# A change to a kernel

A Trainium2 kernel in raw Bass. Each change is traced through the code before it is run; then its result is given, and at the end why.

## The inputs

From the reference program:

~~~python
D_MODEL = 1024
BATCH = 1
SEQ = 256
DEPTH = 2
DEC_BATCH = 1
DEC_SEQ = 256
PAST_LEN = 128
HEAD_DIM = 64
N_Q_HEADS = 8
N_KV_HEADS = 2
Q_PER_KV = N_Q_HEADS // N_KV_HEADS
ATTN_WIDTH = N_Q_HEADS * HEAD_DIM
KV_WIDTH = N_KV_HEADS * HEAD_DIM
WINDOW = 128
ATTN_BLOCK = 128
KEY_SPAN = ATTN_BLOCK + 2 * WINDOW
ROPE_THETA = 10000.0
SSD_HEADS = 16
SSD_HEAD_DIM = 64
SSD_WIDTH = SSD_HEADS * SSD_HEAD_DIM
SSD_GROUPS = 2
SSD_HEADS_PER_GROUP = SSD_HEADS // SSD_GROUPS
SSD_STATE = 128
SSD_CONV = 5
SSD_CHUNK = 128
XBC_WIDTH = SSD_WIDTH + 2 * SSD_GROUPS * SSD_STATE
MIX_WIDTH = ATTN_WIDTH + SSD_WIDTH
IN_PROJ_WIDTH = ATTN_WIDTH + 2 * KV_WIDTH + SSD_WIDTH + XBC_WIDTH + 2 * SSD_HEADS
D_FF = 2816
FFN_CONV = 3
DEEPNORM_ALPHA = (2 * DEPTH) ** 0.25
DEEPNORM_BETA = (8 * DEPTH) ** -0.25
EPS = 1e-5
MASK_VALUE = -1e30
kernel_name = "hymba_style_bidir_ssd_swa_encoder"
_drawn_inputs = setup_inputs
def setup_inputs(seed: int = 0) -> dict:
    key = jax.random.key(seed)
    ks = jax.random.split(key, 24)
    f32 = jnp.float32
    nrm = lambda k, shape: jax.random.normal(k, shape, dtype=f32)
    dt0 = jnp.exp(jax.random.uniform(ks[9], (DEPTH, 2, SSD_HEADS), dtype=f32,
                                     minval=math.log(1e-3), maxval=math.log(1e-1)))
    return {
        "x_prompt": nrm(ks[0], (BATCH, SEQ, D_MODEL)),
        "x_sample": nrm(ks[1], (DEC_BATCH, DEC_SEQ, D_MODEL)),
        "ln_in_g": 1.0 + 0.02 * nrm(ks[2], (D_MODEL,)),
        "ln_in_b": 0.02 * nrm(ks[3], (D_MODEL,)),
        "w_in": nrm(ks[4], (DEPTH, D_MODEL, IN_PROJ_WIDTH)) * D_MODEL ** -0.5,
        "attn_sink": 0.5 * nrm(ks[5], (DEPTH, N_Q_HEADS)),
        "ssd_conv_w": nrm(ks[6], (DEPTH, SSD_CONV, XBC_WIDTH)) * SSD_CONV ** -0.5,
        "ssd_conv_b": 0.02 * nrm(ks[7], (DEPTH, XBC_WIDTH)),
        "ssd_a_log": jnp.log(jax.random.uniform(ks[8], (DEPTH, 2, SSD_HEADS), dtype=f32, minval=1.0, maxval=16.0)),
        "ssd_dt_bias": dt0 + jnp.log(-jnp.expm1(-dt0)),
        "ssd_d": 1.0 + 0.02 * nrm(ks[10], (DEPTH, SSD_HEADS)),
        "ssd_norm_g": 1.0 + 0.02 * nrm(ks[11], (DEPTH, SSD_WIDTH)),
        "w_out": nrm(ks[12], (DEPTH, MIX_WIDTH, D_MODEL)) * (MIX_WIDTH ** -0.5 * DEEPNORM_BETA),
        "ln1_g": 1.0 + 0.02 * nrm(ks[13], (DEPTH, D_MODEL)),
        "ln1_b": 0.02 * nrm(ks[14], (DEPTH, D_MODEL)),
        "w_up": nrm(ks[15], (DEPTH, D_MODEL, 2 * D_FF)) * D_MODEL ** -0.5,
        "ffn_conv_w": nrm(ks[16], (DEPTH, FFN_CONV, D_FF)) * FFN_CONV ** -0.5,
        "ffn_conv_b": 0.02 * nrm(ks[17], (DEPTH, D_FF)),
        "w_down": nrm(ks[18], (DEPTH, D_FF, D_MODEL)) * (D_FF ** -0.5 * DEEPNORM_BETA),
        "ln2_g": 1.0 + 0.02 * nrm(ks[19], (DEPTH, D_MODEL)),
        "ln2_b": 0.02 * nrm(ks[20], (DEPTH, D_MODEL)),
    }
def setup_inputs(seed=0):
    import zlib
    import numpy as np
    out = dict(_drawn_inputs(seed))
    spreads = {}
    factors = {'attn_sink': 8.0,
     'ssd_conv_b': 4.431,
     'ssd_d': 8.0,
     'ssd_norm_g': 6.741,
     'ffn_conv_b': 8.0}
    for name, (base, spread) in spreads.items():
        noise = np.random.default_rng([zlib.crc32(name.encode()), seed]).standard_normal(out[name].shape)
        drawn = base * np.exp(spread * noise) if base else spread * noise
        out[name] = __import__('jax').numpy.asarray(drawn.astype(out[name].dtype))
    for name, factor in factors.items():
        out[name] = (out[name] * factor).astype(out[name].dtype)
    return out
~~~

## The kernel

This version passes the check below. Parts that the changes do not touch are left out, as marked.

~~~python
from contextlib import ExitStack
import functools
import numpy as np
import concourse.bass as bass
from concourse import mybir
F32 = mybir.dt.float32
F32R = mybir.dt.float32r
ALU = mybir.AluOpType
ACT = mybir.ActivationFunctionType
AX_X = mybir.AxisListType.X
P = 128
DEPTH, D_MODEL, SEQ, NSEQ = 2, 1024, 256, 2
TOK = NSEQ * SEQ
BLK = 128
NBLK = TOK // BLK
HEAD = 64
QPK = 4
SSD_HEADS, SSD_WIDTH, STATE = 16, 1024, 128
HPG = 8
D_FF = 2816
CT = D_MODEL // P
FT = D_FF // P
ALPHA = (2 * DEPTH) ** 0.25
EPS = 1e-5
MASK = -1e30
SCALE = HEAD ** -0.5
U_DT = 0
U_K, U_V, U_Q = 1, 2, 3
U_CONV = 7
N_CONV = 12
U_Z = U_CONV + N_CONV
U_OUT = 27
N_OUT = 12
U_UP = U_OUT + N_OUT
U_DOWN = U_UP + 2 * FT
UNITS = U_DOWN + FT
RING = 5
AHEAD = RING - 1
BY_DMA = range(11, 31)
SILU_POOL = range(1, 4)
SQ = 32
LAST = 3
FINAL = 4
PM = {}
PF = {}
def _columns(table, widths):
    at = 0
    for name, w in widths:
        table[name] = (at, at + w)
        at += w
    return at
PM_W = _columns(PM, [("conv_w", N_CONV * 5), ("conv_b", N_CONV), ("norm_g", CT), ("sink", 8),
                     ("a_log", 32), ("dt_bias", 32), ("d_col", CT)])
PF_W = _columns(PF, [("conv_w", FT * 3), ("conv_b", FT), ("ln1_g", CT), ("ln1_b", CT),
                     ("ln2_g", CT), ("ln2_b", CT)])
CN = {}
CN_W = _columns(CN, [("ident", P), ("eps", 1), ("ln_g", CT), ("ln_b", CT), ("upper", P), ("lower", P), ("after", P),
                     ("before", P), ("cos", SEQ), ("sin", SEQ),
                     ("delta", HPG), ("neg_low", 1), ("is_a", 1), ("is_b", 1), ("a_of", 2), ("b_of", 2), ("cap_fwd", P), ("cap_bwd", P), ("fold", 32)])
PAIRS = [(g, t) for g in range(2) for t in range(NBLK)]
PRODS = [(i, kind) for i in range(len(PAIRS)) for kind in ("fwd", "bwd", "off")]
CN_HEAD = CN["upper"][0]
ATTN = [(t, m) for t in range(NBLK) for m in range(2)]
A0 = 8
AV_AT = {A0 + 6: 0, A0 + 9: 1}
CB_AT = {12: (0, 1), 13: (2,), 15: (3,)}
TOP = float(np.finfo(np.float32).max)
def mixer_schedule():
    steps = []
    for n in range(U_OUT):
# ... lines 71 to 76 left out
        if U_Z <= n < U_OUT - 1:
            steps += [("SW", n - U_Z)]
        if 0 <= i < 8:
            steps += [("AS", i), ("AM", i)]
        if n - 1 - U_CONV in SILU_POOL:
            steps += [("SIL2", n - 1 - U_CONV)]
        if i == 8:
            steps += [("PT", 7), ("SIL2", n - 1 - U_CONV), ("XS", n - 1 - U_CONV)]
        j = n - 2 - U_CONV
        if n in CB_AT:
            steps += [("CB", c) for c in CB_AT[n]]
        if 4 <= j < N_CONV:
            steps += [("T", j)]
# ... lines 90 to 99 left out
        a = n - 19
        if a >= 1:
            steps += [("SF", a), ("SE", 3 * a + 2)]
        if 0 <= i < 8:
            steps += [("AX", i)]
        steps += [("SH" if n >= U_CONV else "S", n + AHEAD)]
        if n in (16, 17):
            steps += [("MV", 1 if n == 16 else 3)]
        steps += [("F", n)]
        if n == 5:
            steps += [("AA", 0), ("AO", 0), ("SM", 0)]
        if U_CONV <= n < U_Z:
            steps += [("F1", n), ("F2", n)]
        if 0 <= i < 8:
            steps += [("AD", i), ("AN", i)]
        if U_CONV <= n < U_Z:
            steps += [("F3", n)]
        if 1 <= i < 7:
            steps += [("PT", i - 1)]
        if 1 <= i < 8 and n - 1 - U_CONV not in SILU_POOL:
            steps += [("SIL2", n - 1 - U_CONV), ("XS", n - 1 - U_CONV)]
        if i == 7:
            steps += [("PT", i - 1)]
        if n == 15:
            steps += [("MV", 0)]
        if n == 18:
            steps += [("SE", 1), ("SF", 0)]
        if U_CONV <= n < U_Z:
            steps += [("SILU", n - U_CONV)]
            if n == 17:
                steps += [("SB", 0), ("SC", 0)]
            if not 0 <= i < 8:
                steps += [("SIL2", n - U_CONV)]
            if n == 18:
                steps += [("SE", 2)]
            if n - U_CONV >= 4 and i >= 8:
                steps += [("XS", n - U_CONV)]
            if n == 16:
                steps += [("MV", 2)]
            if n == U_Z - 1:
                steps += [("SL", n - 1 + AHEAD)]
        if a >= 0:
            if a >= 1:
                steps += [("SD", a - 1)]
            if a < 7:
# ... lines 145 to 173 left out
SCHED = mixer_schedule()
FIRST_BANK = 2
PAIR_BANK = (2, 0, 4, 6)
TP_BANKS = ((2, 3, 0, 1), (4, 5, 6, 7))
NORMS = 2 * DEPTH + 1
def unit_bank(n):
    return FIRST_BANK + n if n < 2 else n % 2
def trunk(nc, x_in, units, pm_d, pf_d, cn_d, gb_d, h_d, y_d):
    ctx = ExitStack()
    with ctx:
        def sb(name, shape, dt=F32):
            return ctx.enter_context(nc.sbuf_tensor(name, shape, dt))
        def sem(name):
            return ctx.enter_context(nc.semaphore(name))
        STEP = 2048
# ... lines 189 to 194 left out
        KB = 1024
        ARENA_KB = 106
# ... lines 197 to 212 left out
        less_sink = sb("less_sink", [P, 2 * QPK])
        def at(name, kb, shape, dtype=F32, start=None):
            return nc.alloc_sbuf_tensor_at(name, shape, dtype, offset=(base if start is None else start) + int(kb * KB))
        hb = at("hb", 0, [P, NBLK, D_MODEL], start=base_h)
        ha = at("ha", 0, [P, NBLK, D_MODEL])
        zs = at("zs", 0, [P, CT, TOK], start=base_h)
        bc = at("bc", 0, [P, 4, TOK])
        ropet = [at("ropet0", 0, [P, TOK]), at("ropet1", 2, [P, TOK])]
        own_w = at("own_w", 8, [P, 2, NBLK, P], F32R)
        off_w = at("off_w", 16, [P, 2, NBLK, P], F32R)
        qk = at("qk", 20, [P, 5, TOK])
        sqr = [at(f"sqr{n}", kb, [P, TOK]) for n, kb in enumerate((20, 22, 24, 26))]
        rms_sum = [at("rms_sum0", 28, [P, TOK]), at("rms_sum1", 30, [P, TOK])]
        rms_hi, rms_lo = at("rms_hi", 20, [P, TOK], F32R), at("rms_lo", 22, [P, TOK], F32R)
        v_tm = at("v_tm", 30, [P, NBLK, P])
        zt = at("zt", 32, [P, TOK])
        sc = [at("sc0", 34, [P, QPK, SEQ]), at("sc1", 38, [P, QPK, SEQ])]
        v_rep = at("v_rep", 0, [P, TOK // SQ, P], start=base_h)
        p_t = at("p_t", 90, [P, 2, SEQ // SQ, QPK, 2, SQ])
        cv = at("cv", 8, [P, 2, TOK], start=base_h)
        xsc = at("xsc", 12, [P, 2, TOK], start=base_h)
        ahi = at("ahi", 42, [P, N_OUT, TOK], F32R)
        alo = at("alo", 66, [P, N_OUT, TOK], F32R)
        xs_tm = at("xs_tm", 50, [P, NBLK, SSD_WIDTH])
        cb = at("cb", 74, [P, 2, 8, P])
        x_d = [at("x_d0", 82, [P, 4, TOK]), at("x_d1", 0, [P, 4, TOK])]
        heads = [at(f"heads{t}", kb, [P, HPG, P], F32R) for t, kb in enumerate((20, 24, 34, 38))]
        sp = at("sp", 90, [P, 8, 128])
        la_sides = at("la_sides", 100, [P, 8 * 64 + 16])
        ln_dt = at("ln_dt", 103, [P, 16, 2, 2, 8])
        own_hi = at("own_hi", 94, [P, TOK], F32R)
        own_z = at("own_z", 96, [P, TOK], F32R)
        off_hi = at("off_hi", 98, [P, 2, P], F32R)
        off_z = at("off_z", 99, [P, 2, P], F32R)
        e_fwd = [at("e_fwd0", 90, [P, HPG, P]), at("e_fwd1", 94, [P, HPG, P])]
        e_bwd = at("e_bwd", 98, [P, HPG, P])
        e_off = [at("e_off0", 28, [P, HPG, P]), at("e_off1", 102, [P, HPG, P])]
        hfm = at("hfm", 94, [P, CT, SEQ])
        gb = at("gb", 94, [P, 2, D_MODEL])
        junk = at("junk", 102, [P, D_MODEL])
        y1 = at("y1", 88, [P, D_MODEL])
        std = at("std", 92, [P, TOK])
        uhi = at("uhi", 0, [P, FT, TOK], F32R)
# ... lines 256 to 259 left out
        ps = ctx.enter_context(nc.psum_tensor("ps", [P, 8, 512], F32))
        def f(view):
            return view.bitcast(F32)
        def cst(name, lo=0, hi=None):
            a, b = CN[name]
            return cn[:, a + lo:(b if hi is None else a + hi)]
        def pmc(name, lo=0, hi=None):
            a, b = PM[name]
            return pm[:, a + lo:(b if hi is None else a + hi)]
        ident = cst("ident")
# ... lines 270 to 276 left out
        dt_copied, dt_abs, dt_exp = sem("dt_copied"), sem("dt_abs"), sem("dt_exp")
# ... lines 278 to 283 left out
        conv_tanh, silu_done = sem("conv_tanh"), sem("silu_done")
# ... lines 285 to 287 left out
        v_spread, tanh_raw = sem("v_spread"), sem("tanh_raw")
# ... lines 289 to 291 left out
        y_sum, gated = sem("y_sum"), sem("gated")
        as_const, as_full, as_max = sem("as_const"), sem("as_full"), sem("as_max")
        as_exp, as_den, as_norm = sem("as_exp"), sem("as_den"), sem("as_norm")
        pt_done, ah_done, al_done = sem("pt_done"), sem("ah_done"), sem("al_done")
        rms_sq, rms_pair, rms_mm, rms_std = sem("rms_sq"), sem("rms_pair"), sem("rms_mm"), sem("rms_std")
# ... lines 297 to 310 left out
        aux_use, aux_free, aux_counted = {}, [], {}
        def take(use, free, counted, key, releases, counts=True):
            use[key] = len(free)
            free.append(releases)
            if counts:
                counted[key] = len(counted) + 1
# ... lines 317 to 339 left out
        AUX_N = len(aux_counted)
        def aux_bank(key):
            return 6 + aux_use[key] % 2
        def wait_aux_free(eng, L, key):
            n = aux_use[key] - 2
            if n >= 0:
                for s, per, count in aux_free[n]:
                    eng.wait_ge(s, L * per + count)
        def wait_aux_full(eng, L, key):
            eng.wait_ge(aux_full, L * AUX_N + aux_counted[key])
        def unit(L, n):
            return L * UNITS + n
        def by_dma(m):
            return m < DEPTH * UNITS and m % UNITS in BY_DMA
        def splits(m):
            return sum(not by_dma(n) for n in range(m))
        def adds(m):
            return sum(by_dma(n) for n in range(m))
        def wait_split(eng, m):
            if by_dma(m):
                eng.wait_ge(low_added[m % RING], 16 * sum(by_dma(n) and n % RING == m % RING for n in range(m + 1)))
            else:
                eng.wait_ge(unit_split, splits(m + 1))
        def wait_high(eng, idx, s, j):
            eng.wait_ge(ln_hi, (idx * NSEQ + s) * 4 + j + 1)
        def wait_low(eng, idx, s, j):
            if idx == 0 and s == 0:
                eng.wait_ge(entry_low, j + 1)
            elif idx == 0:
                eng.wait_ge(h_low, j + 1)
            elif j < 2:
                eng.wait_ge(h_low, (idx * NSEQ + s) * 2 + j + 1)
            else:
                eng.wait_ge(h_lows, ((idx - 1) * NSEQ + s) * 2 + j - 1)
        def summed(idx, t):
            return idx * NBLK + max(idx - 1, 0) + t + 1 + (1 if idx and t == NBLK - 1 else 0)
        def transposed(s, c):
            return ps[:, TP_BANKS[s][c // 2], (c % 2) * SEQ:(c % 2 + 1) * SEQ]
        def pair_of(x, s, j):
            return x[:, 2 * j:2 * j + 2, token_cols(s)]
        def dt_raw(m):
            return raw[:, m % RING, 0:CT * 32].rearrange("p (c n) -> p c n", n=32)
        def dt_part(w, m, low):
            return w[:, m % RING, :].rearrange("p (c n) -> p c n", n=P)[:, :, 32 * low:32 * low + 32]
        def token_cols(s):
            return slice(s * SEQ, (s + 1) * SEQ)
        def valued(n):
            return ps[:, 4 + n % 4, 0:2 * QPK * SQ].rearrange("p (j t q) -> p j t q", j=QPK, q=SQ)
        def attended(x, n):
            b, a = divmod(n, 4)
            return x[:, 0:QPK, b * SEQ:(b + 1) * SEQ].rearrange("p j (t q) -> p j t q", t=2)[:, :, :, a * SQ:(a + 1) * SQ]
        def norm_columns(idx):
            if idx == 0:
                return cst("ln_g"), cst("ln_b")
            which = "ln1" if idx % 2 else "ln2"
            (g0, g1), (b0, b1) = PF[which + "_g"], PF[which + "_b"]
            return pf[:, g0:g1], pf[:, b0:b1]
        block = ctx.enter_context(nc.Block())
        @block.sync
        def _(sp_eng):
            def load(m):
                if m >= RING:
                    sp_eng.wait_ge(unit_used, m - RING + 1)
                if m % UNITS == U_DT:
                    sp_eng.dma_start(raw[:, m % RING, 0:CT * 32], units[m][:, 0:CT * 32]).then_inc(raw_loaded[m % RING], 16)
                else:
                    sp_eng.dma_start(raw[:, m % RING, :], units[m]).then_inc(raw_loaded[m % RING], 16)
            def load_gb(idx):
                sp_eng.dma_start(gb[:], gb_d[idx].unsqueeze(0).broadcast_to((P, 2, D_MODEL))).then_inc(gb_loaded, 16)
# ... lines 409 to 419 left out
            for L in range(DEPTH):
                for n in range(UNITS):
# ... lines 422 to 433 left out
                    if n == U_CONV + RING:
                        sp_eng.wait_ge(v_done, L + 1)
                        sp_eng.wait_ge(h_spilled, L * 16 + 16)
                        for a in range(P // SQ):
                            for q in range(BLK // SQ):
                                sp_eng.dma_start(v_rep[a * SQ:(a + 1) * SQ, q::BLK // SQ, :],
                                                 v_tm[q * SQ:(q + 1) * SQ, :, :]).then_inc(v_spread, 16)
                    if n == U_DOWN + RING + 1:
                        wait_low(sp_eng, 2 * L + 1, 1, 1)
# ... lines 443 to 453 left out
        def _(pool):
            def lows(idx):
                for s in range(NSEQ):
                    first = idx == 0 and s == 0
                    for j in () if idx == 0 and s else range(4) if first else (2, 3):
                        pool.wait_ge(ln_hi, (idx * NSEQ + s) * 4 + j + 1)
                        nc.gpsimd.tensor_tensor(pair_of(hlo, s, j), hfm[:, 2 * j:2 * j + 2, :], f(pair_of(hhi, s, j)),
                                                ALU.subtract).then_inc(entry_low if first else h_lows, 1)
            nc.gpsimd.memset(avg[:], 1.0 / D_MODEL).then_inc(avg_set, 1)
            for L in range(DEPTH):
                if L:
                    wait_low(pool, 2 * L, 1, 1)
                    wait_low(pool, 2 * L, 1, 3)
                else:
                    pool.wait_ge(x_loaded[1], 16)
                pool.dma_start(pm[:], pm_d[L]).then_inc(pm_loaded, 16)
                pool.dma_start(pf[:], pf_d[L]).then_inc(pf_loaded, 16)
                if L == 0:
                    lows(0)
                    pool.wait_ge(ln_normed, NBLK)
                nc.gpsimd.memset(ln_dt[:, :, :, 1, :], 0.0).then_inc(ln_zeroed, 1)
                nc.gpsimd.memset(la_sides[:, 512:528], 0.0).then_inc(ln_zeroed, 1)
                nc.gpsimd.memset(f(off_w[:]), 0.0).then_inc(off_zeroed, 1)
                pool.wait_ge(pm_loaded, L * 16 + 16)
                for what, i in SCHED:
                    if what in ("S", "SH") and by_dma(unit(L, i - 1)):
                        m = unit(L, i - 1)
                        pool.wait_ge(low_minus, adds(m + 1))
                        pool.dma_start(wlo[:, m % RING, :], units[m], accum_op=ALU.add).then_inc(low_added[m % RING], 16)
                    elif what == "AN":
                        pool.wait_ge(as_den, L * 8 + i + 1)
                        for kt in range(2):
                            keys = sc[i % 2][:, :, kt * P:(kt + 1) * P]
                            nc.gpsimd.tensor_tensor(keys, keys, ast[:, i % 2, 5, :].unsqueeze(2).broadcast_to((P, QPK, P)),
                                                    ALU.mult).then_inc(as_norm, 1)
                    elif what == "SIL2" and i in SILU_POOL:
                        pool.wait_ge(conv_tanh, L * N_CONV + i + 1)
                        pool.wait_ge(silu_done, L * N_CONV + i)
                        nc.gpsimd.tensor_tensor(bc[:, i, :], bc[:, i, :], cv[:, i % 2, :], ALU.mult).then_inc(silu_done, 1)
                    elif what == "XS":
                        if i == 8:
                            pool.wait_ge(cb_done, L * 8 + 8)
                        pool.wait_ge(silu_done, L * N_CONV + i + 1)
                        c = i - 4
                        nc.gpsimd.tensor_tensor(x_d[c // 4][:, c % 4, :], xsc[:, i % 2, :],
                                                pmc("d_col", c, c + 1).broadcast_to((P, TOK)), ALU.mult).then_inc(xd_done, 1)
                    elif what == "MV":
                        if i == 0:
                            pool.wait_ge(cum_done, L + 1)
                            pool.wait_ge(as_full, L * 8 + 8)
                        elif i == 2:
                            pool.wait_ge(pt_done, L * 8 + 7)
                        elif i == 3:
                            pool.wait_ge(pt_done, L * 8 + 8)
                        nc.gpsimd.tensor_tensor(heads[i][:],
                                                cum_a[:, i * P:(i + 1) * P].unsqueeze(1).broadcast_to((P, HPG, P)),
# ... lines 510 to 515 left out
        def _(act):
            A = nc.scalar.activation
            def split(m):
                if m < DEPTH * UNITS:
                    act.wait_ge(raw_loaded[m % RING], (m // RING) * 16 + 16)
                    if m % UNITS == U_DT:
                        A(dt_part(whi, m, 0), dt_raw(m), ACT.Copy).then_inc(unit_hi, 1)
                    else:
                        A(whi[:, m % RING, :], raw[:, m % RING, :], ACT.Copy).then_inc(unit_hi, 1)
                    if by_dma(m):
                        act.wait_ge(unit_hi, m + 1)
                        A(wlo[:, m % RING, :], f(whi[:, m % RING, :]), ACT.Copy, scale=-1.0).then_inc(low_minus, 1)
            def squares(idx, t):
                act.wait_ge(ln_mu, (idx - 1) * NBLK + t + 1)
                A(junk[:], hb[:, t, :], ACT.Square, bias=st[:, t, 1:2], accum_out=st[:, t, 2:3]).then_inc(ln_var, 1)
                act.wait_ge(ln_var, (idx - 1) * NBLK + t + 1)
                A(st[:, t, 3:4], st[:, t, 2:3], ACT.Sqrt, scale=1.0 / D_MODEL, bias=cst("eps")).then_inc(ln_std, 1)
            def root_first(t):
                act.wait_ge(ln_sum, t + 1)
                A(st[:, t, 3:4], st[:, t, 2:3], ACT.Sqrt, bias=cst("eps")).then_inc(ln_std, 1)
            def wide(idx, s, j):
                gam, bet = norm_columns(idx)
# ... lines 538 to 548 left out
            def high(idx, s, j):
                if j % 2:
                    act.wait_ge(fm_odd, (idx * NSEQ + s) * 4 + j + 1)
                else:
                    act.wait_ge(fm_even, (idx * NSEQ + s) * 4 + j + 2)
                A(pair_of(hhi, s, j), hfm[:, 2 * j:2 * j + 2, :], ACT.Copy).then_inc(ln_hi, 1)
            def highs(idx, s):
                wide(idx, s, 1)
                high(idx, s, 0)
                high(idx, s, 1)
                high(idx, s, 2)
                wide(idx, s, 3)
                high(idx, s, 3)
# ... lines 562 to 575 left out
            def root_table():
                A(spare[:], cst("eps"), ACT.Sqrt).then_inc(ln_table, 1)
            act.wait_ge(cn_head, 16)
            root_table()
# ... lines 580 to 590 left out
            act.wait_ge(avg_set, 1)
            A(avg_r[:], avg[:], ACT.Copy).then_inc(as_const, 1)
            for L in range(DEPTH):
                act.wait_ge(pm_loaded, L * 16 + 16)
                for what, i in SCHED:
                    if what in ("S", "SH"):
                        split(unit(L, i))
                    elif what == "E" and i == U_DT:
                        act.wait_ge(unit_used, L * UNITS + i + 1)
                        A(zt[0:64, :], ps[0:64, unit_bank(i), :], ACT.Copy).then_inc(dt_copied, 1)
                    elif what == "E" and U_CONV <= i < U_Z:
                        j = i - U_CONV
                        act.wait_ge(unit_used, L * UNITS + i + 1)
                        if j >= 2:
                            act.wait_ge(silu_done, L * N_CONV + j - 1)
                        elif j == 0:
                            act.wait_ge(h_spilled, L * 16 + 16)
                        A(cv[:, j % 2, :], ps[:, i % 2, :], ACT.Identity, scale=pmc("conv_w", 5 * j + 2, 5 * j + 3),
                          bias=pmc("conv_b", j, j + 1)).then_inc(conv_center, 1)
                    elif what == "E" and i < U_Z:
                        m = i - U_K
                        act.wait_ge(unit_used, L * UNITS + i + 1)
                        if i != U_V:
                            n = 0 if i == U_K else i - U_Q + 1
                            if n >= 2:
                                act.wait_ge(rope_done, L * 5 + n - 1)
                            for q in range(4):
                                A(ropet[n % 2][32 * q:32 * q + 32, :], ps[32 * (q ^ 1):32 * (q ^ 1) + 32, unit_bank(i), :],
                                  ACT.Copy).then_inc(rope_swapped, 1)
                        else:
                            wait_aux_full(act, L, ("DTT", 0))
                        dst = zt[:] if i == U_V else qk[:, 4 if i == U_K else i - U_Q, :]
                        A(dst, ps[:, unit_bank(i), :], ACT.Copy).then_inc(proj_copied, 1)
                    elif what == "E":
                        c = i - U_Z
                        act.wait_ge(unit_used, L * UNITS + i + 1)
                        if c >= 1:
                            act.wait_ge(zs_done, L * CT + c)
                        A(zt[:], ps[:, i % 2, :], ACT.Tanh, scale=0.5).then_inc(tanh_done, 1)
                    elif what == "SILU":
                        act.wait_ge(conv_taps, L * 4 * N_CONV + 4 * i + 4)
                        if i == 0:
                            act.wait_ge(rope_done, L * 5 + 5)
                        if i >= 6:
                            wait_aux_full(act, L, ("T", i - 2))
                            act.wait_ge(xd_done, L * 8 + i - 5)
                        dst = bc[:, i, :] if i < 4 else xsc[:, i % 2, :]
                        if i in SILU_POOL:
                            A(dst, cv[:, i % 2, :], ACT.Tanh, scale=0.5).then_inc(tanh_raw, 1)
                            act.wait_ge(tanh_raw, L * len(SILU_POOL) + i - SILU_POOL[0] + 1)
                            A(dst, dst, ACT.Copy, bias=1.0).then_inc(conv_tanh, 1)
                        else:
                            A(dst, cv[:, i % 2, :], ACT.Tanh, scale=0.5).then_inc(conv_tanh, 1)
                    elif what == "SP":
                        act.wait_ge(dt_abs, L + 1)
                        A(sp[:, 2, :], sp[:, 1, :], ACT.Exp, scale=-1.0).then_inc(dt_exp, 1)
# ... lines 647 to 650 left out
                    elif what == "SM":
                        wait_aux_full(act, L, ("AA", 0))
                        A(own_hi[:], ps[:, aux_bank(("AA", 0)), :], ACT.Copy).then_inc(own_high, 1)
                        wait_aux_full(act, L, ("AO", 0))
                        for d in range(2):
                            rows = slice(d * 64, d * 64 + 64)
                            src = ps[rows, aux_bank(("AO", 0)), :].rearrange("p (a b s) -> p a b s", b=2, s=P)[:, :, d, :]
                            A(off_hi[rows, :, :], src, ACT.Copy).then_inc(off_high, 1)
                    elif what == "T":
                        wait_aux_full(act, L, ("T", i))
                        A(xs_tm[:, :, (i - 4) * P:(i - 3) * P], ps[:, aux_bank(("T", i)), :].rearrange("p (t c) -> p t c", c=P),
                          ACT.Copy, scale=0.5).then_inc(t_evac, 1)
                    elif what == "CB":
                        wait_aux_full(act, L, (what, i))
# ... lines 665 to 669 left out
                    elif what == "VT":
                        wait_aux_full(act, L, ("VT", 0))
                        A(v_tm[:], ps[:, aux_bank(("VT", 0)), :].rearrange("p (t c) -> p t c", c=P),
                          ACT.Copy).then_inc(v_done, 1)
                    elif what == "SE":
                        i, kind = PRODS[i]
# ... lines 676 to 695 left out
                    elif what == "AV":
                        wait_aux_full(act, L, ("AVP", i // 4))
                        A(attended(ahi, i), valued(i), ACT.Copy).then_inc(ah_done, 1)
                    elif what == "SQ":
                        act.wait_ge(gated, L * 8 + (4 if i < 4 else 8))
                        if i >= 4:
                            act.wait_ge(rms_pair, L * 7 + (1 if i < 6 else 2))
                        A(sqr[i % 4][:], zs[:, i, :], ACT.Square).then_inc(rms_sq, 1)
                    elif what == "RS":
                        act.wait_ge(rms_pair, L * 7 + 7)
                        A(rms_hi[:], rms_sum[0][:], ACT.Copy).then_inc(rms_high, 1)
                    elif what == "RMS":
                        act.wait_ge(rms_mm, L + 1)
                        A(std[:], ps[:, aux_bank(("RS", 0)), :], ACT.Sqrt, bias=cst("eps")).then_inc(rms_std, 1)
                    elif what == "RN":
                        act.wait_ge(ssd_normed, L * CT + i + 1)
                        A(ahi[:, QPK + i, :], zs[:, i, :], ACT.Copy).then_inc(sh_done, 1)
                act.wait_ge(pf_loaded, L * 16 + 16)
                layer_norm(2 * L + 1, unit(L, U_UP))
                def glu(k):
# ... lines 716 to 727 left out
                    act.wait_ge(glu_done, L * FT + k + 1)
                    A(uhi[:, k, :], guf[:], ACT.Copy).then_inc(glu_hi, 1)
                for k in range(FT):
                    glu(k)
# ... lines 732 to 741 left out
        def _(pe):
            mm = nc.tensor.matmul
            def three(out, slot, cols, xhi, xlo, start, stop):
                mm(out, whi[:, slot, cols], xhi, start=start, stop=False)
                mm(out, whi[:, slot, cols], xlo, start=False, stop=False)
                return mm(out, wlo[:, slot, cols], xhi, start=False, stop=stop)
            def by_columns(slot, bank, between=None):
                for c in range(CT):
                    if between and c == CT // 2:
                        between()
                    last = three(ps[:, bank, :], slot, slice(c * P, (c + 1) * P), hhi[:, c, :], hlo[:, c, :],
                                 c == 0, c == CT - 1)
                last.then_inc(unit_used, 1)
            def in_reach(a):
                near = P // SQ
                both = [(kb, slice(0, 2)) for kb in range(a, near + a + 1)]
                first = [(kb, slice(0, 1)) for kb in range(a)]
                second = [(kb, slice(1, 2)) for kb in range(near + a + 1, 2 * near)]
                return both + first + second
            def values(L, b):
                pe.wait_ge(v_spread, (L + 1) * 256)
                pe.wait_ge(pt_done, L * 8 + 4 * b + 4)
                wait_aux_free(pe, L, ("AVP", b, "first"))
# ... lines 765 to 778 left out
            def keep_warm(n, bank):
                for _ in range(n):
                    mm(ps[:, bank, 0:P], avg[:], avg[:], start=True, stop=True)
            def part(idx, used, n, s, kind, tiles):
                slot, bank = (used + n) % RING, (FIRST_BANK, FIRST_BANK + 1, 0)[n]
                for c in tiles:
                    x = (hlo if kind == "hi lo" else hhi)[:, c, token_cols(s)]
                    w = (wlo if kind == "lo hi" else whi)[:, slot, c * P:(c + 1) * P]
                    out = ps[:, bank, token_cols(s)]
                    if n == 0 and idx % 2 == 0:
                        out, w = ps[0:64, bank, token_cols(s)], whi[:, slot, c * P:c * P + 64]
                    stop = c == CT - 1 and kind == ("hi lo" if n == 0 and idx % 2 == 0 else "lo hi")
                    last = mm(out, w, x, start=c == 0 and kind == "hi hi", stop=stop, skip_group_check=True)
                    if s and stop:
                        last.then_inc(unit_used, 1)
# ... lines 794 to 878 left out
            def transposes(idx, t):
                s = t // 2
                pe.wait_ge(ln_normed, idx * NBLK + t + 1)
                pe.wait_ge(ln_sum, summed(idx, 2 * s + 1))
                for c in range(CT):
                    last = nc.tensor.transpose(transposed(s, c)[:, (t % 2) * BLK:(t % 2 + 1) * BLK],
                                               hb[:, t, c * P:(c + 1) * P], ident)
                last.then_inc(tp_full, 1)
            def three_rows(bank, slot, xhi, xlo, start, stop):
                t, half = divmod(bank, 2)
                rows, cols = slice(t * BLK, (t + 1) * BLK), slice(half * 512, (half + 1) * 512)
                mm(ps[:, bank, :], xhi[:, rows], whi[:, slot, cols], start=start, stop=False)
                mm(ps[:, bank, :], xlo[:, rows], whi[:, slot, cols], start=False, stop=False)
                return mm(ps[:, bank, :], xhi[:, rows], wlo[:, slot, cols], start=False, stop=stop)
            def by_rows(slot, xhi, xlo, start=False, before=None, banks=range(8), ends=True):
                for b in banks:
                    if before and b in before:
                        pe.wait_ge(*before[b])
                    last = three_rows(b, slot, xhi, xlo, start, False)
                if ends:
                    last.then_inc(unit_used, 1)
# ... lines 900 to 917 left out
            def final_units(units4, used):
                for t in range(NBLK):
                    for half in range(2):
                        for j, (slot, xhi, xlo) in enumerate(units4):
                            if t == 0 and half == 0:
                                wait_split(pe, used + j)
                            last = three_rows(2 * t + half, slot, xhi, xlo, False, j == FINAL - 1)
                        if half or t == NBLK - 1:
                            last.then_inc(acc_done, 1)
# ... lines 927 to 941 left out
            for L in range(DEPTH):
                for what, i in SCHED:
# ... lines 944 to 950 left out
                    elif what == "G" and i < U_OUT:
                        if i < 4:
                            pass
                        elif U_CONV <= i - 2 < U_Z:
                            pe.wait_ge(conv_taps, L * 4 * N_CONV + 4 * (i - 2 - U_CONV) + 4)
                        elif U_K <= i - 2 < U_CONV:
                            pe.wait_ge(proj_copied, L * 6 + i - 2 - U_K + 1)
                        elif i - 2 >= U_Z:
                            pe.wait_ge(zs_done, L * CT + i - 2 - U_Z + 1)
# ... lines 960 to 988 left out
                        pe.wait_ge(al_done, L * 8 + 8)
                        by_rows(unit(L, u) % RING, ahi[:, u - U_OUT, :], alo[:, u - U_OUT, :], u == U_OUT, banks=banks, ends=False)
                    elif what == "DTT":
                        pe.wait_ge(dt_copied, L + 1)
                        for t in range(NBLK):
                            last = mm(ps[:, aux_bank((what, i)), t * 32:(t + 1) * 32],
                                      zt[0:64, t * BLK:(t + 1) * BLK], cst("fold")[0:64, :], start=True, stop=True)
                        last.then_inc(aux_full, 1)
                    elif what == "AA":
                        pe.wait_ge(la_done, L * 2 + 2)
                        pe.wait_ge(ln_done, L + 1)
                        pe.wait_ge(ln_zeroed, L * 2 + 2)
                        wait_aux_free(pe, L, (what, i))
# ... lines 1002 to 1022 left out
                    elif what == "T":
                        pe.wait_ge(silu_done, L * N_CONV + i + 1)
                        wait_aux_free(pe, L, (what, i))
                        src = bc[:, i, :] if i < 4 else xsc[:, i % 2, :]
# ... lines 1027 to 1030 left out
                    elif what == "CB":
                        pe.wait_ge(silu_done, L * N_CONV + 4)
                        wait_aux_free(pe, L, (what, i))
                        b = i // 2
# ... lines 1035 to 1037 left out
                        last.then_inc(aux_full, 1)
                    elif what == "VT":
                        pe.wait_ge(proj_copied, L * 6 + 2)
                        wait_aux_free(pe, L, (what, i))
                        for t in range(NBLK):
                            last = nc.tensor.transpose(ps[:, aux_bank((what, i)), t * BLK:(t + 1) * BLK],
                                                       zt[:, t * BLK:(t + 1) * BLK], ident)
                        last.then_inc(aux_full, 1)
                    elif what == "SB":
                        g, t = PAIRS[i]
                        if i == 0:
                            pe.wait_ge(as_const, 1)
                            pe.wait_ge(own_done, L * 2 + 2)
# ... lines 1051 to 1090 left out
                    elif what == "AS":
# ... lines 1092 to 1096 left out
                        for n in range(2):
                            for g in range(2):
                                rows = slice(g * HEAD, (g + 1) * HEAD)
                                last = mm(ps[:, 2 + g, n * SEQ:(n + 1) * SEQ],
                                          qk[rows, 2 * m + n, t * BLK:(t + 1) * BLK],
                                          qk[rows, 4, (t // 2) * SEQ:(t // 2 + 1) * SEQ], start=True, stop=True,
                                          skip_group_check=True)
                        last.then_inc(as_full, 1)
                    elif what == "RS":
                        wait_aux_free(pe, L, (what, i))
                        pe.wait_ge(rms_high, L + 1)
                        mm(ps[:, aux_bank((what, i)), :], avg_r[:], rms_hi[:], start=True, stop=False)
                        pe.wait_ge(rms_low, L + 1)
                        mm(ps[:, aux_bank((what, i)), :], avg_r[:], rms_lo[:], start=False, stop=True).then_inc(rms_mm, 1)
                first_units(2 * L + 1, unit(L, U_UP))
                for k in range(1, FT):
# ... lines 1113 to 1139 left out
        def _(dve):
            V = nc.vector
            def split(m):
                if m < DEPTH * UNITS and not by_dma(m):
                    dve.wait_ge(unit_hi, m + 1)
                    if m % UNITS == U_DT:
                        V.tensor_tensor(dt_part(whi, m, 1), dt_raw(m), f(dt_part(whi, m, 0)),
                                        ALU.subtract).then_inc(unit_split, 1)
                        return
                    V.tensor_tensor(wlo[:, m % RING, :], raw[:, m % RING, :], f(whi[:, m % RING, :]),
                                    ALU.subtract).then_inc(unit_split, 1)
            def gain(idx, h, i):
                t, row = i % NBLK, i // NBLK
                if i == 0:
                    dve.wait_ge(gb_loaded, idx * 16 + 16)
                if row:
                    dve.wait_ge(affined, idx * 2 * NBLK + t + 1)
                V.tensor_tensor(h[:, t, :], h[:, t, :], gb[:, row, :], ALU.add if row else ALU.mult).then_inc(affined, 1)
            def sums(idx, t):
                dve.wait_ge(acc_done, (idx - 1) * NBLK + t + 1)
                dve.wait_ge(affined, (idx - 1) * 2 * NBLK + NBLK + t + 1)
                h = ha if idx % 2 else hb
                V.scalar_tensor_tensor(out=hb[:, t, :].rearrange("p (b n) -> p b n", b=2),
                                       in0=h[:, t, :].rearrange("p (b n) -> p b n", b=2), scalar=ALPHA,
                                       in1=ps[:, 2 * t:2 * t + 2, :], op0=ALU.mult, op1=ALU.add,
                                       accum_out=st[:, t, 0:1]).then_inc(ln_sum, 1)
                dve.wait_ge(ln_sum, summed(idx, t))
                V.tensor_scalar(st[:, t, 1:2], st[:, t, 0:1], -1.0 / D_MODEL, None, ALU.mult).then_inc(ln_mu, 1)
# ... lines 1168 to 1183 left out
            def moments(t):
                for half in range(2):
                    dve.wait_ge(x_loaded[t], 16)
                    V.bn_stats(moms[:, t, half, :], hb[:, t, half * 512:(half + 1) * 512]).then_inc(ln_half, 1)
                dve.wait_ge(ln_half, 2 * t + 2)
                V.bn_aggr(st[:, t, 1:3], moms[:, t, :, :]).then_inc(ln_sum, 1)
            def normed_first(t):
                rstd(0, t)
                dve.wait_ge(ln_rstd, t + 1)
                if t == 1:
                    for half in range(2):
                        x = hb[:, t, half * 512:(half + 1) * 512]
                        V.tensor_scalar(x, x, st[:, t, 1:2], st[:, t, 3:4], ALU.subtract, ALU.mult).then_inc(
                            ln_normed if half else entry_cols, 1)
                else:
                    V.tensor_scalar(hb[:, t, :], hb[:, t, :], st[:, t, 1:2], st[:, t, 3:4], ALU.subtract,
                                    ALU.mult).then_inc(ln_normed, 1)
            def rstd(idx, t):
                dve.wait_ge(ln_std, idx * NBLK + t + 1)
                V.reciprocal(st[:, t, 3:4], st[:, t, 3:4]).then_inc(ln_rstd, 1)
            def normed(idx, t):
                rstd(idx, t)
                dve.wait_ge(ln_rstd, idx * NBLK + t + 1)
                V.tensor_scalar(hb[:, t, :], hb[:, t, :], st[:, t, 1:2], st[:, t, 3:4], ALU.add, ALU.mult).then_inc(ln_normed, 1)
# ... lines 1208 to 1220 left out
            def low(idx, s, j):
                dve.wait_ge(ln_hi, (idx * NSEQ + s) * 4 + j + 1)
                V.tensor_tensor(pair_of(hlo, s, j), hfm[:, 2 * j:2 * j + 2, :], f(pair_of(hhi, s, j)),
                                ALU.subtract).then_inc(h_low, 1)
# ... lines 1225 to 1266 left out
            def chain(ins):
                count[0] += 1
                ins.then_inc(link, 1)
                dve.wait_ge(link, count[0])
            for L in range(DEPTH):
                dve.wait_ge(pm_loaded, L * 16 + 16)
                chain(V.tensor_scalar(less_sink[:], pmc("sink"), -1.0, None, ALU.mult))
                for what, i in SCHED:
# ... lines 1275 to 1306 left out
                    elif what == "SX":
                        X, AB = sp[:, 0, :], sp[:, 1, :]
# ... lines 1309 to 1338 left out
                    elif what == "SP2":
                        X, E_ = sp[:, 0, :], sp[:, 2, :]
# ... lines 1341 to 1425 left out
                        chain(V.scalar_tensor_tensor(out=other, in0=cst("after" if t % 2 else "before").unsqueeze(1).broadcast_to((P, QPK, P)),
                                                     scalar=MASK / SCALE, in1=other, op0=ALU.mult, op1=ALU.add))
# ... lines 1428 to 1547 left out
    def by_columns(w):
        n = w.shape[1] // P
        return w.reshape(CT, P, n, P).transpose(2, 1, 0, 3).reshape(n, P, D_MODEL)
    def channels(v):
        return v.reshape(-1, P).T
    def by_halves(v):
        return v.reshape(-1, 2, 2, 2, 4).transpose(0, 1, 3, 2, 4).reshape(-1, 32)
    def everywhere(v):
        return np.broadcast_to(v.reshape(1, -1), (P, v.size))
# ... lines 1557 to 1595 left out
def kernel(**inputs):
# ... lines 1597 to 1600 left out
    for name, a in lay_out(**{k: np.asarray(v) for k, v in inputs.items()}).items():
        a = np.ascontiguousarray(a)
        arrays[f"in_{name}"] = a
        args.append(nc.dram_tensor(f"in_{name}", a.shape, mybir.dt.from_np(a.dtype), kind="ExternalInput").ap())
    h_d = nc.dram_tensor("h_kept", (P, NBLK, D_MODEL), F32, kind="Internal").ap()
    y_d = nc.dram_tensor("out_y", (NBLK, P, D_MODEL), F32, kind="ExternalOutput").ap()
# ... lines 1607 to 1611 left out
~~~

## The check

Each version is built for the chip and then run in the instruction-level simulator with its race detector on. The run must end, and the outputs must be finite and agree with the reference within bounds. A version can fail by a data race, a semaphore race, a deadlock, NaN or inf, wrong values, a read of memory that it has not written, or a refusal by the build. The simulator fills memory that was never written with NaN and refuses most reads of bytes that still belong to an earlier tile.

## Change 1, to the kernel above

~~~diff
--- before.py
+++ after.py
@@ -37,7 +37,7 @@
 RING = 5
 AHEAD = RING - 1
 BY_DMA = range(11, 31)
-SILU_POOL = range(1, 4)
+SILU_POOL = (1, 2, 3, 6, 7)
 SQ = 32
 LAST = 3
 FINAL = 4
@@ -80,6 +80,8 @@
             steps += [("AS", i), ("AM", i)]
         if n - 1 - U_CONV in SILU_POOL:
             steps += [("SIL2", n - 1 - U_CONV)]
+            if n - 1 - U_CONV >= 4:
+                steps += [("XS", n - 1 - U_CONV)]
         if i == 8:
             steps += [("PT", 7), ("SIL2", n - 1 - U_CONV), ("XS", n - 1 - U_CONV)]
         j = n - 2 - U_CONV
@@ -103,8 +105,12 @@
         if 0 <= i < 8:
             steps += [("AX", i)]
         steps += [("SH" if n >= U_CONV else "S", n + AHEAD)]
-        if n in (16, 17):
-            steps += [("MV", 1 if n == 16 else 3)]
+        if n == 7:
+            steps += [("MV", 0)]
+        if n == 8:
+            steps += [("MV", 1)]
+        if n == 16:
+            steps += [("MV", 2)]
         steps += [("F", n)]
         if n == 5:
             steps += [("AA", 0), ("AO", 0), ("SM", 0)]
@@ -114,14 +120,10 @@
             steps += [("AD", i), ("AN", i)]
         if U_CONV <= n < U_Z:
             steps += [("F3", n)]
-        if 1 <= i < 7:
+        if 1 <= i < 8:
             steps += [("PT", i - 1)]
         if 1 <= i < 8 and n - 1 - U_CONV not in SILU_POOL:
             steps += [("SIL2", n - 1 - U_CONV), ("XS", n - 1 - U_CONV)]
-        if i == 7:
-            steps += [("PT", i - 1)]
-        if n == 15:
-            steps += [("MV", 0)]
         if n == 18:
             steps += [("SE", 1), ("SF", 0)]
         if U_CONV <= n < U_Z:
@@ -135,7 +137,7 @@
             if n - U_CONV >= 4 and i >= 8:
                 steps += [("XS", n - U_CONV)]
             if n == 16:
-                steps += [("MV", 2)]
+                steps += [("MV", 3)]
             if n == U_Z - 1:
                 steps += [("SL", n - 1 + AHEAD)]
         if a >= 0:
@@ -225,7 +227,7 @@
         rms_sum = [at("rms_sum0", 28, [P, TOK]), at("rms_sum1", 30, [P, TOK])]
         rms_hi, rms_lo = at("rms_hi", 20, [P, TOK], F32R), at("rms_lo", 22, [P, TOK], F32R)
         v_tm = at("v_tm", 30, [P, NBLK, P])
-        zt = at("zt", 32, [P, TOK])
+        zt, early = at("zt", 28, [P, TOK]), at("early", 24, [P, TOK])
         sc = [at("sc0", 34, [P, QPK, SEQ]), at("sc1", 38, [P, QPK, SEQ])]
         v_rep = at("v_rep", 0, [P, TOK // SQ, P], start=base_h)
         p_t = at("p_t", 90, [P, 2, SEQ // SQ, QPK, 2, SQ])
@@ -236,7 +238,7 @@
         xs_tm = at("xs_tm", 50, [P, NBLK, SSD_WIDTH])
         cb = at("cb", 74, [P, 2, 8, P])
         x_d = [at("x_d0", 82, [P, 4, TOK]), at("x_d1", 0, [P, 4, TOK])]
-        heads = [at(f"heads{t}", kb, [P, HPG, P], F32R) for t, kb in enumerate((20, 24, 34, 38))]
+        heads = [at(f"heads{t}", kb, [P, HPG, P], F32R) for t, kb in enumerate((12, 30, 34, 38))]
         sp = at("sp", 90, [P, 8, 128])
         la_sides = at("la_sides", 100, [P, 8 * 64 + 16])
         ln_dt = at("ln_dt", 103, [P, 16, 2, 2, 8])
@@ -246,7 +248,7 @@
         off_z = at("off_z", 99, [P, 2, P], F32R)
         e_fwd = [at("e_fwd0", 90, [P, HPG, P]), at("e_fwd1", 94, [P, HPG, P])]
         e_bwd = at("e_bwd", 98, [P, HPG, P])
-        e_off = [at("e_off0", 28, [P, HPG, P]), at("e_off1", 102, [P, HPG, P])]
+        e_off = [at("e_off0", 20, [P, HPG, P]), at("e_off1", 102, [P, HPG, P])]
         hfm = at("hfm", 94, [P, CT, SEQ])
         gb = at("gb", 94, [P, 2, D_MODEL])
         junk = at("junk", 102, [P, D_MODEL])
@@ -489,7 +491,8 @@
                     elif what == "SIL2" and i in SILU_POOL:
                         pool.wait_ge(conv_tanh, L * N_CONV + i + 1)
                         pool.wait_ge(silu_done, L * N_CONV + i)
-                        nc.gpsimd.tensor_tensor(bc[:, i, :], bc[:, i, :], cv[:, i % 2, :], ALU.mult).then_inc(silu_done, 1)
+                        x = bc[:, i, :] if i < 4 else xsc[:, i % 2, :]
+                        nc.gpsimd.tensor_tensor(x, x, cv[:, i % 2, :], ALU.mult).then_inc(silu_done, 1)
                     elif what == "XS":
                         if i == 8:
                             pool.wait_ge(cb_done, L * 8 + 8)
@@ -500,7 +503,8 @@
                     elif what == "MV":
                         if i == 0:
                             pool.wait_ge(cum_done, L + 1)
-                            pool.wait_ge(as_full, L * 8 + 8)
+                        elif i == 1:
+                            pool.wait_ge(v_spread, (L + 1) * 256)
                         elif i == 2:
                             pool.wait_ge(pt_done, L * 8 + 7)
                         elif i == 3:
@@ -597,7 +601,7 @@
                         split(unit(L, i))
                     elif what == "E" and i == U_DT:
                         act.wait_ge(unit_used, L * UNITS + i + 1)
-                        A(zt[0:64, :], ps[0:64, unit_bank(i), :], ACT.Copy).then_inc(dt_copied, 1)
+                        A(early[0:64, :], ps[0:64, unit_bank(i), :], ACT.Copy).then_inc(dt_copied, 1)
                     elif what == "E" and U_CONV <= i < U_Z:
                         j = i - U_CONV
                         act.wait_ge(unit_used, L * UNITS + i + 1)
@@ -619,7 +623,7 @@
                                   ACT.Copy).then_inc(rope_swapped, 1)
                         else:
                             wait_aux_full(act, L, ("DTT", 0))
-                        dst = zt[:] if i == U_V else qk[:, 4 if i == U_K else i - U_Q, :]
+                        dst = early[:] if i == U_V else qk[:, 4 if i == U_K else i - U_Q, :]
                         A(dst, ps[:, unit_bank(i), :], ACT.Copy).then_inc(proj_copied, 1)
                     elif what == "E":
                         c = i - U_Z
@@ -637,7 +641,7 @@
                         dst = bc[:, i, :] if i < 4 else xsc[:, i % 2, :]
                         if i in SILU_POOL:
                             A(dst, cv[:, i % 2, :], ACT.Tanh, scale=0.5).then_inc(tanh_raw, 1)
-                            act.wait_ge(tanh_raw, L * len(SILU_POOL) + i - SILU_POOL[0] + 1)
+                            act.wait_ge(tanh_raw, L * len(SILU_POOL) + SILU_POOL.index(i) + 1)
                             A(dst, dst, ACT.Copy, bias=1.0).then_inc(conv_tanh, 1)
                         else:
                             A(dst, cv[:, i % 2, :], ACT.Tanh, scale=0.5).then_inc(conv_tanh, 1)
@@ -992,7 +996,7 @@
                         pe.wait_ge(dt_copied, L + 1)
                         for t in range(NBLK):
                             last = mm(ps[:, aux_bank((what, i)), t * 32:(t + 1) * 32],
-                                      zt[0:64, t * BLK:(t + 1) * BLK], cst("fold")[0:64, :], start=True, stop=True)
+                                      early[0:64, t * BLK:(t + 1) * BLK], cst("fold")[0:64, :], start=True, stop=True)
                         last.then_inc(aux_full, 1)
                     elif what == "AA":
                         pe.wait_ge(la_done, L * 2 + 2)
@@ -1041,7 +1045,7 @@
                         wait_aux_free(pe, L, (what, i))
                         for t in range(NBLK):
                             last = nc.tensor.transpose(ps[:, aux_bank((what, i)), t * BLK:(t + 1) * BLK],
-                                                       zt[:, t * BLK:(t + 1) * BLK], ident)
+                                                       early[:, t * BLK:(t + 1) * BLK], ident)
                         last.then_inc(aux_full, 1)
                     elif what == "SB":
                         g, t = PAIRS[i]
~~~

### Trace

1. Hunks in order.
 - `SILU_POOL` becomes `(1, 2, 3, 6, 7)`, so conv tiles 6 and 7 get Pool's final multiply (`silu_done`, `tanh_raw`).
 - An `XS` step follows the Pool `SIL2` for tiles >= 4.
 - `MV` 0..3 move to n = 7, 8, 16 and 16's end. `PT` 6 goes before the `SIL2` slot at i = 7.
 - `zt` moves 32 to 28 KB; new `early` at 24; `heads0` 20 to 12; `heads1` 24 to 30; `e_off0` 28 to 20.
 - Pool `SIL2` picks `bc` or `xsc`. `MV` 0 loses `as_full`; `MV` 1 gains `v_spread`.
 - DT and V copies, `DTT` and `VT` use `early`. The `tanh_raw` count uses `.index`.

2. SIL2/XS coverage by hand. n=7 has i=-1, so the last branch emits SIL2 0. n=8 has tile 0 and i=0, emitting none. n=9, 10, 11 emit Pool SIL2 1, 2, 3. n=12, 13 emit SIL2 4, 5 with XS 4, 5. n=14, 15 emit Pool SIL2 6, 7 with XS 6, 7. n=16 emits SIL2 8 and XS 8 at the start, and SIL2 9 with XS 9 at the end; n=17, 18 give 10, 11. Each tile appears once, and XS covers 4..11 once.

3. `tanh_raw`: five increments per layer, in the order 1, 2, 3, 6, 7. For L=1, i=6 the wait is 5+3+1=9, the ninth increment. All come from ACT and each is waited for before the next, so the count is exact.

4. Pool SIL2 6: `x = xsc[:, 0, :]`. It waits `conv_tanh` 7 and `silu_done` 6, then multiplies (tanh+1) by `cv[:, 0, :]`. All operands are SBUF F32, legal for GpSimd. `E` for conv j=8 overwrites `cv[0]` after `silu_done >= 7`, which includes this multiply. SILU 8 overwrites `xsc[0]` after T 6 is full and `xd_done >= 3` (XS 4, 5, 6). Those waits close the reuse.

5. Can DVE's SIL2 8 increment `silu_done` before Pool's SIL2 7? DVE's SIL2 body is not printed. In the starting version DVE's tile 4 followed Pool's tile 3, and `E` 4 waited only for three, so that transition also needed an order beyond that wait. Whether its form covers the second Pool run cannot be read; open, with no printed fault.

6. Pool blocking on 6 and 7. SIL2 6 at n=14 needs SILU 6 at the end of n=13, which needs T 4 (n=13) and `xd_done` 1 (XS 4, n=12). SIL2 7 at n=15 needs T 5 (n=14) and XS 5 (n=13). DVE's PT 5 at n=14 concerns AN 5, issued by Pool at n=13. Every dependence points back in the schedule.

7. `heads0` at 12..16 KB: 8*128*4 = 4096 bytes. `own_w` is 8..12 and `off_w` 16..20, so the printed mixer views leave it free. `ha` 0..16 and `uhi` 0..44 belong to the norm/FFN phase. For L=1, MV 0 waits `cum_done`, which follows that layer's projections, behind the previous down projection on PE. `ha`'s reload waits are left out; it also covers `x_d1` at 0..8, needed by the last group's sums. The dropped `as_full` protected `qk[0]` and `qk[1]` at 20..24, no longer the target.

8. Does MV 0 at n=7 hang on `cum_done`? The AA/AO/SM chain starts at n=5, and `own_hi`, `off_hi` at 94..100 lie under `p_t` (90..106), which the attention steps from n=8 fill. The cumulative sums therefore belong before that. AA's Pool-side need, `ln_zeroed`, is met before the loop. No cycle appears.

9. `heads1` at 30..34 KB covers `v_tm` (30..32) and the vacated 32..34. MV 1 waits `v_spread >= (L+1)*256`: 4*4 DMAs at 16 each make 256 per layer, so only the full total passes, and all reads of `v_tm` have ended. ACT's write of `v_tm` is behind `v_done`. Hang? Sync issues these at n = 12, whose ring reload needs unit 7 used; F 7 precedes MV 1, and `BY_DMA` starts at 11, so unit 7 needs nothing from Pool. `h_spilled` is already needed by conv tile 0 on ACT. Closed.

10. MV 2 waits `pt_done` 7, covering PT 0..6, and `sc0` was last used by 6. MV 3 waits 8, for `sc1`. PT 6 is at n=15 and PT 7 at the start of n=16. The completion order of MV remains 0, 1, 2, 3.

11. `early` at 24..26 is `qk[2]` (20 + 2*2). DT goes in at unit 0; unit 2's copy waits `DTT` full before overwriting. `qk[2]` is written by `E` of unit 5. Are the `VT` transposes done then? `VT` follows `proj_copied` 2, and its ACT step waits `aux_full`. G 4 waits for that same copy, so VT can sit at n=4. If VT is scheduled before E 5, that ACT wait orders everything. VT's place is in left-out lines, so this stays unconfirmed. All printed users of the V and DT data moved to the new name.

12. `zt` at 28..30 is `qk[4]`. The first tanh waits unit 19's `unit_used`. AS 7, the last reader of the keys, is issued at n=15 on PE; the Trainium skill's TensorE page states that matmuls complete in program order. That closes the key tile.

13. `zt` also shares 28..30 with `rms_sum0`. The old `e_off0` (28..32) shared it too, and served pair 6, whose SE 20 is at n=25 and SD 6 at n=26. Sums then start around the end of the Z units. The last read of `zt` (F 26) and the rms pair steps are left out; the order is plausible, not proven.

14. `e_off0` at 20..24: over `qk[0]`, `qk[1]`, free after AS 7; SE 2 is at n=18. It also shares with `sqr0`, `sqr1`. SQ 0 waits only `gated` 4. Could group 0 be gated before pair 6's `e_off0` has been consumed? Previously those squares lay over `heads0`, last used by pair 4, so the old placement does not settle it. The SQ steps are in left-out schedule lines; the squares feed a sum needing all eight tiles, so they fit after the pairs. No printed line shows an early SQ.

15. Weighing. No certain fault appears. The riskiest new access is ACT's write of `qk[2]` over `early`, closed by VT's `wait_aux_full` if VT precedes E 5; next is `sqr0` over `e_off0`. Each would show as a data race. The new waits fit the new addresses exactly, so the forecast is a pass, with a race as the alternative.

Verdict before the run: it passes the check (chance of passing: 66 in 100).

### Result

The version failed with a data race.

~~~text
RaceCondition: Single-core race (core 0)
WRITE(sqr0_59) without proper synchronization with prior op READ(e_off0_96) which is PE instruction #1141, but this WRITE is only synchronized with PE instructions through #1138.
Prior Instruction I-3917 :  PE Matmult out=[dt.float32@ps_set+3072:[[4096, 64], [1, 128]]] in=[dt.float32@e_off0_96_set:[[1024, 128], [1, 128]], dt.float32@xs_tm_78_set+3584:[[4096, 128], [1, 64]]] start_tensor_calc=False stop_tensor_calc=True tile_size=(128, 64) tile_position=(0, 0) 
Current Instruction I-1324 : ACT Activation wait:S[gated]>=4 out=[dt.float32@sqr0_59_set:[[512, 128], [1, 512]]] in=[dt.float32@zs_52_set:[[4096, 128], [1, 512]], 0, 1, 0] func=ActivationFunctionType.Square  update:S[rms_sq]++1
~~~

## Trying a fix

ACT's Square into `sqr0`, I-1324, follows only `gated` >= 4. It is ordered behind PE through #1138, not behind PE #1141, which reads `e_off0`. `xs_tm` plus 3584 is block 3, group 1 (3 * 1024 + 512), so the read is likely pair 6's off product. The line that moved `e_off0` to 20..24 KB set it off: `sqr0` and `sqr1` lie at 20 and 22. Step 14 saw the overlap but dismissed it. Squares 0 to 3 need four gated pairs only, so space that group 0 has released would do. `x_d0`, 82..90, qualifies: its tiles serve group 0. A later count, `gated` 8, might deadlock in the unseen schedule. `rms_sum0` likewise now lies under live `zt`, so it goes to 86.

~~~diff
--- before.py
+++ after.py
@@ -224,6 +224,6 @@
         off_w = at("off_w", 16, [P, 2, NBLK, P], F32R)
         qk = at("qk", 20, [P, 5, TOK])
-        sqr = [at(f"sqr{n}", kb, [P, TOK]) for n, kb in enumerate((20, 22, 24, 26))]
-        rms_sum = [at("rms_sum0", 28, [P, TOK]), at("rms_sum1", 30, [P, TOK])]
+        sqr = [at(f"sqr{n}", kb, [P, TOK]) for n, kb in enumerate((82, 84, 24, 26))]
+        rms_sum = [at("rms_sum0", 86, [P, TOK]), at("rms_sum1", 30, [P, TOK])]
         rms_hi, rms_lo = at("rms_hi", 20, [P, TOK], F32R), at("rms_lo", 22, [P, TOK], F32R)
         v_tm = at("v_tm", 30, [P, NBLK, P])
~~~

`sqr0`, `sqr1` and `rms_sum0` take 82..88 KB, clear of `e_off0` and `zt`. Four gated pairs should end every read of `x_d0`, and `alo` reaches those bytes only after the norm has consumed the sums. The risks are an unseen late reader of `x_d0`, an unseen view there, and races hidden until now: `rms_sum1` over `heads1`, `early` under `qk[2]`, or `heads0` beneath `ha`. The addresses add no wait, so a new deadlock is unlikely; a pass is favoured. Chance of passing: 77 in 100.

The patched version passed the check.

The run confirms that moving the buffers cures the race; no wait was added and no overlap of work given up. It was not run on a chip. Two readings are guesses at left-out lines: that `gated` counts pairs, and that `rms_sum0` "now lies under live `zt`". The addresses do overlap, but no run showed a race there, so that hunk is unproven. That `x_d0` is released at `gated` 4 also rested on left-out lines.

## Why change 1 failed

The rule comes from the code, with the message: a scratch buffer that is first written once group 0 is gated may lie only on bytes whose last reader is covered by that wait or by another order already in force. The starting kernel had `heads0` and `heads1` under the squares; pairs 4 and 5 are probably the last to need them, and their use was likely ordered before the squares. The Trainium skill's architecture page says engines run in parallel and unsynchronised access to the same memory is a real hazard: ACT can overwrite a PE operand on a chip (not run).

The trace in hindsight. Step 14 asked the right question, then closed it with "the squares feed a sum needing all eight tiles, so they fit after the pairs". The sum's end says nothing about when its first inputs are written. The printed `4 if i < 4 else 8` lets squares 0 to 3 run on half of the `gated` count, and `PAIRS` puts all of group 1 after group 0. `PRODS` gives "off" products to every pair, so `e_off` is live through group 1. Together these lines pointed to a wait too weak for the new address.

Step 13 had already placed pair 6's use of `e_off0` at n=25 and n=26; step 14 did not set that against the square's wait. Step 15's "The new waits fit the new addresses exactly" overlooked that the square's wait was never touched. Its first-ranked risk, `early` over `qk[2]`, still stands in the patched version, which ran without a race. Step 13's `zt` over `rms_sum0` is gone from the patched version, so its run does not settle that doubt.

To carry over. When a buffer is moved onto bytes that a later phase reuses, take that phase's first write and check that its own wait, or another order already in force, covers the last reader of the new occupant; a wait on half the groups need not cover a buffer that the other half still reads.
